# A change to a kernel

A Trainium2 kernel in Tile. Each change is traced through the code before it is run; then its result is given, and at the end why.

## The inputs

From the reference program:

~~~python
D_MODEL = 1024
BATCH = 1
SEQ = 512
DEPTH = 1
N_META = 16
CHUNK = 128
PAD = CHUNK - N_META
RET_HEADS = 4
RET_DK = D_MODEL // RET_HEADS
RET_DV = 2 * RET_DK
SB_HEADS = D_MODEL // 64
SB_DH = 64
D_FF = -(-8 * D_MODEL // (3 * 256)) * 256
ROPE_BASE = 10000.0
NORM_EPS = 1e-6
GN_EPS = 1e-5
PROJ_SPLIT = (
    RET_HEADS * RET_DK,
    RET_HEADS * RET_DK,
    RET_HEADS * RET_DV,
    RET_HEADS * RET_DV,
    SB_HEADS * SB_DH,
    SB_HEADS * SB_DH,
    SB_HEADS * SB_DH,
    D_MODEL,
    D_MODEL,
)
PROJ_WIDTH = sum(PROJ_SPLIT)
HEAD_DIM = 64
MIX_WIDTH = D_MODEL
W_A = MIX_WIDTH // 2
W_B = MIX_WIDTH - W_A
N_HEADS_A = W_A // HEAD_DIM
N_HEADS_B = W_B // HEAD_DIM
CONV_A_WIDTH = 3
CONV_B_WIDTH = 31
IN_PROJ_WIDTH = 3 * W_A + 2 * W_B
D_FF_2 = ((8 * D_MODEL // 3 + 255) // 256) * 256
RMS_EPS = 1e-6
LN_EPS = 1e-5
_drawn_inputs = setup_inputs
def setup_inputs(seed=0):
    out = dict(first_inputs(seed))
    for name, value in second_inputs(seed + 1).items():
        if name != "x":
            out[name + "_2"] = value
    return out
def setup_inputs(seed=0):
    import zlib
    import numpy as np
    out = dict(_drawn_inputs(seed))
    spreads = {}
    factors = {'norm_mix_post': 2.669,
     'norm_ffn_pre': 2.716,
     'norm_ffn_post': 12.965,
     'conv_b_bias_2': 43.416,
     'ln_b_gain_2': 155.24,
     'ln_b_bias_2': 200.0,
     'pre_mix_norm_2': 4.566,
     'post_mix_norm_2': 15.38,
     'pre_ffn_norm_2': 3.675,
     'post_ffn_norm_2': 17.784,
     'meta_tokens_2': 2.678}
    for name, (base, spread) in spreads.items():
        noise = np.random.default_rng([zlib.crc32(name.encode()), seed]).standard_normal(out[name].shape)
        drawn = base * np.exp(spread * noise) if base else spread * noise
        out[name] = __import__('jax').numpy.asarray(drawn.astype(out[name].dtype))
    for name, factor in factors.items():
        out[name] = (out[name] * factor).astype(out[name].dtype)
    return out
~~~

## The kernel

This version passes the check below. Parts that the changes do not touch are left out, as marked.

~~~python
from contextlib import ExitStack
import numpy as np
import concourse.bass as bass
import concourse.tile as tile
from concourse import mybir
from concourse.masks import make_identity
F32 = mybir.dt.float32
F32R = mybir.dt.float32r
BF16 = mybir.dt.bfloat16
AF = mybir.ActivationFunctionType
ALU = mybir.AluOpType
PSUM = bass.MemoryType.PSUM
D = 1024
T = 512
NM = 16
L = T + NM
# ... lines 17 to 55 left out
    for mm in range(4):
# ... lines 57 to 94 left out
def shape_constants():
# ... lines 96 to 104 left out
    s = np.arange(NM)[None, :, None]
    decm = np.exp(log_g * (t + NM - s)) * scale
    mask = np.where(np.arange(128)[None, :] >= np.arange(128)[:, None], -1e30, 0.0)
    return rot, dec.astype(np.float32), decm.astype(np.float32), mask.astype(np.float32)
class Later:
    def __init__(self, engine, deadline, n, ins, fn, after, ring):
        self.engine, self.deadline, self.n, self.ins, self.fn, self.done = engine, deadline, n, ins, fn, False
        self.after, self.ring = after, ring
class Order:
    def __init__(self):
        self.now, self.n, self.tasks = 0.0, 0, []
        self.clock, self.ready, self.used = {}, {}, {}
        self.waiting, self.readers = [], {}
    def op(self, engine, cost, outs, ins):
        t = max([self.clock.get(engine, 0.0)] + [self.ready.get(x.tensor.name, 0.0) + 130.0 for x in ins]) + cost
# ... lines 120 to 122 left out
        for x in outs:
            self.ready[x.tensor.name] = t + (2200.0 if engine == "dma" else 0.0)
    def left(self, *tiles):
        return max(0.0, max(self.ready.get(x.tensor.name, 0.0) for x in tiles) + 100.0 - self.now)
    def need(self, *tiles):
        self.now += self.left(*tiles)
    def spawn(self, gen, delay=0.0):
        t = [self.now + delay, self.n, gen, False]
# ... lines 131 to 141 left out
    def tick(self):
        while True:
            t = self._next()
            if t is None or t[0] > self.now:
# ... lines 146 to 148 left out
    def _advance(self, t):
        t[0] = 1e18
        try:
            d = next(t[2])
            t[0] = self.now + max(d, 1.0)
# ... lines 154 to 156 left out
    def when(self, engine, slack, ins, fn, src=(), into=None, after=0.0, ring=None):
        e = Later(engine, self.now + slack, self.n, ins, fn, after, ring)
        self.n += 1
        self.waiting.append(e)
        for x in src:
# ... lines 162 to 165 left out
    def at(self, e):
        return max([e.after] + [self.ready.get(x.tensor.name, 0.0) + 130.0 for x in e.ins])
    def run(self, e):
        self.waiting.remove(e)
        e.fn()
        e.done = True
    def force(self, entries):
        i = 0
        while i < len(entries):
            if not entries[i].done:
                self.run(entries[i])
            i += 1
    def dispatch(self):
        while True:
            c = [e for e in self.waiting if e.engine == "pe" and self.at(e) <= self.now and (e.ring is None or e.ring.free())]
# ... lines 181 to 183 left out
        for engine in ("act", "vec"):
            while True:
                free = max(self.clock.get(engine, 0.0), self.now)
                if free > self.now + LOOK:
                    break
                c = [e for e in self.waiting if e.engine == engine and self.at(e) <= free + 100.0]
# ... lines 190 to 192 left out
    def until(self, cond):
        while not cond():
            t = self._next()
            self.now = max(self.now, min(t[0] if t else 1e18, self.now + 100.0))
            self.tick()
    def done(self, t):
        self.until(lambda: t[3])
    def finish(self, entries):
        self.until(lambda: all(e.done for e in entries))
class Engine:
    def __init__(self, engine, order, name):
        self.engine, self.order, self.name = engine, order, name
    def cost(self, op, out, ins, kw):
# ... lines 206 to 215 left out
        sb = [x for x in ins if x.tensor.space != PSUM]
# ... lines 217 to 230 left out
class Ring:
    def __init__(self, pool, order, bufs):
        self.pool, self.order, self.bufs, self.live = pool, order, bufs, []
    def tile(self, shape, dt, **kw):
        if len(self.live) == self.bufs:
            old = self.live.pop(0)
            self.order.force(self.order.readers.pop(old, []))
            self.order.now = max(self.order.now, self.order.used.get(old, 0.0) + 100.0)
        t = self.pool.tile(shape, dt, **kw)
        self.live.append(t.tensor.name)
        return t
    def free(self):
        od, live = self.order, self.live
        return len(live) < self.bufs or (all(e.done for e in od.readers.get(live[0], []))
                                         and od.used.get(live[0], 0.0) + 100.0 <= od.now)
class Stream:
    def __init__(self, sync, act, vec, order, raw, pool_hi, pool_lo, src, plan, n_raws):
        self.sync, self.act, self.vec, self.order, self.raw, self.pools, self.src, self.plan = sync, act, vec, order, raw, (pool_hi, pool_lo), src, plan
# ... lines 249 to 251 left out
    def load(self, upto):
        while self.n_raw < min(upto, len(self.plan)):
            t = self.raw.tile([128, 1024], F32, tag="wr", name="wr")
            self.sync.dma_start(out=t, in_=self.src[self.n_raw])
            self.raws[self.n_raw] = t
            self.n_raw += 1
    def split(self, upto, wait=True):
        while self.n_split < min(upto, len(self.plan)):
            self.load(self.n_split + 1)
            n, work = self.n_split, []
            raw = self.raws.pop(n)
# ... lines 263 to 266 left out
            def high(n=n, hi=hi, lo=lo, raw=raw, work=work, slack=slack):
                self.act.activation(hi, raw, AF.Copy)
                self.order.when("vec", slack, (hi,), lambda: low(n, hi, lo, raw), (), work)
            def low(n, hi, lo, raw):
                self.vec.tensor_tensor(lo, raw, hi.bitcast(F32), op=ALU.subtract)
                self.load(n + 1 + self.n_raws)
            self.order.when("act", slack, (raw,), high, (), work)
# ... lines 274 to 279 left out
    def get(self, spec, ahead=2):
        assert self.plan[self.n_got] == spec, (self.plan[self.n_got], spec)
        self.split(self.n_got + 1)
        hi, lo, work = self.parts.pop(self.n_got)
# ... lines 284 to 287 left out
def body(tc, io, plan):
    nc = tc.nc
    with ExitStack() as ctx:
        pers = ctx.enter_context(tc.tile_pool(name="pers", bufs=1))
        rawp = ctx.enter_context(tc.tile_pool(name="rawp", bufs=3))
        whp = ctx.enter_context(tc.tile_pool(name="whp", bufs=4))
        wlp = ctx.enter_context(tc.tile_pool(name="wlp", bufs=4))
        gpool = ctx.enter_context(tc.tile_pool(name="gpool", bufs=2))
        stat = ctx.enter_context(tc.tile_pool(name="stat", bufs=8))
        ctx.enter_context(tc.manual_schedule())
        od = Order()
        act, vec, pool, sync = (Engine(x, od, n) for x, n in (
            (nc.scalar, "act"), (nc.vector, "vec"), (nc.gpsimd, "pool"), (nc.sync, "dma")))
        ws = Stream(sync, act, vec, od, rawp, whp, wlp, io["w"], plan, 3)
        A = slice(None)
        def cs(c0, n):
            return slice(c0, c0 + n)
        def pr(x, *idx):
            return (x[0][idx], x[1][idx])
        def stall(*xs):
            for x in xs:
                if not x.tensor.name.startswith(PARTWISE):
                    od.now = max(od.now, od.ready.get(x.tensor.name, 0.0) + 100.0)
        def mm(out, a, b, start, stop):
            stall(a, b)
            nc.tensor.matmul(out, lhsT=a, rhs=b, start=start, stop=stop)
            od.now += max(107.0, out.shape[-1] / 2.38)
            od.ready[out.tensor.name] = od.now
# ... lines 316 to 319 left out
        def transpose(out, x):
            p = x.shape[0]
            stall(x)
            nc.tensor.transpose(out, x, ident[:p, :p])
            od.now += 107.0
            od.ready[out.tensor.name] = od.now
        def split(hi, lo, src):
            act.activation(hi, src, AF.Copy)
            vec.tensor_tensor(lo, src, hi.bitcast(F32), op=ALU.subtract)
# ... lines 329 to 372 left out
        def when_norm(x, P, g, col0, into, after=0.0):
# ... lines 374 to 398 left out
        def when_split(hi, lo, src, into):
            def high():
                act.activation(hi, src, AF.Copy)
                od.when("vec", STEP, (hi,), lambda: vec.tensor_tensor(lo, src, hi.bitcast(F32), op=ALU.subtract), (src,), into)
            od.when("act", STEP, (src,), high, (src,), into)
        def half(src, g, t, into, then):
            s = small("ssh")
            def square():
                act.activation(t, src, AF.Square, accum_out=s)
                od.when("vec", STEP, (src,), mult, (src, t), into)
            def mult():
                vec.tensor_tensor(t, src, g, op=ALU.mult)
                then(s)
            od.when("act", STEP, (src,), square, (src, t), into)
# ... lines 413 to 431 left out
        def xfeat(spec, P, act=None, act0=NM):
            w = ws.get(spec)
            ps = P.tile([128, 512], F32, tag="mm", name="ps_x")
# ... lines 435 to 440 left out
                ps = P.tile([128, 512], F32, tag="mm", name="ps_l")[:, 0:HALF]
                featT(w, [(ps, HALF * i, HALF)], hT)
                if then:
                    then(i, ps)
                out.append(ps)
            return out
        def zeroed(tp, shape, n):
            ts = [tp.tile(shape, F32R, name="st%d" % i, tag="st%d_%d" % (i, shape[1])) for i in range(n)]
            for t in ts:
                pool.memset(t.bitcast(F32), 0.0)
            return ts
        def stack(t, hi2, lo, src):
            act.activation(t[0:16], src, AF.Copy)
            act.activation(t[hi2:hi2 + 16], src, AF.Copy)
            vec.tensor_tensor(t[lo:lo + 16], src, t[0:16].bitcast(F32), op=ALU.subtract)
        def nat_block(base, emit_x, emit_m, P, amid=None, ahead=2):
            w = []
            for kk in range(2):
                c = ws.get(_blk("w_in", 512 * kk, 4, base, 256), ahead)
                w.append([x.rearrange("p (k c) -> p k c", c=256) for x in c])
            for c in range(4):
                ps = P.tile([128, 512], F32, tag="mm", name="ps_n")
                for k in range(8):
                    od.tick()
                    mm3(ps[:, 0:256], pr(hT, A, k, cs(NM + 128 * c, 128)), pr(w[k // 4], A, k % 4, A), k == 0, k == 7)
                    if amid and k == 4:
                        amid(c)
                emit_x(c, ps[:, 0:256])
            if emit_m is not None:
                ps = P.tile([128, 512], F32, tag="mm", name="ps_m")
                for k in range(8):
                    od.tick()
                    wk = pr(w[k // 4], A, k % 4, A)
                    if k:
                        mm(ps[0:16, 0:256], mst[:, k, 0:16], wk[1], False, False)
                    mm(ps[0:48, 0:256], mst[:, k, :], wk[0], k == 0, k == 7)
                    if not k:
                        mm(ps[0:16, 0:256], mst[:, k, 0:16], wk[1], False, False)
                ma = mwork.tile([16, 256], F32, tag="ma", name="ma")
                act.activation(ma, ps[32:48, 0:256], AF.Copy)
                mb = mwork.tile([16, 256], F32, tag="mb", name="mb")
                vec.tensor_tensor(mb, ma, ps[0:16, 0:256], op=ALU.add)
                emit_m(mb)
        mixer1 = ExitStack()
        mwork = mixer1.enter_context(tc.tile_pool(name="mwork", bufs=1))
        mst = mixer1.enter_context(tc.tile_pool(name="mstp", bufs=1)).tile([128, 8, 48], F32R, name="mst")
        front = ExitStack()
        F = front.enter_context(tc.tile_pool(name="F", bufs=1, side="right"))
        x0 = [F.tile([128, 1024], F32, tag="xin%d" % c, name="xin") for c in range(5)]
        for hf in range(2):
            sync.dma_start(out=x0[0][:, cs(512 * hf, 512)], in_=io["x"][0:128, cs(512 * hf, 512)])
        g = load_g(0)
        ws.load(1)
        sync.dma_start(out=x0[1], in_=io["x"][128:256])
        ws.load(2)
        sync.dma_start(out=x0[2], in_=io["x"][256:384])
        sync.dma_start(out=x0[3], in_=io["x"][384:512])
        sync.dma_start(out=x0[4][:NM], in_=io["meta"])
        maskf = mwork.tile([128, 128], F32, name="maskf")
        sync.dma_start(out=maskf, in_=io["mask"])
        ws.load(3)
        ones = F.tile([128, 512], BF16, name="ones")
        nc.gpsimd.memset(ones, 1.0)
        ident = pers.tile([128, 128], F32, name="ident")
        make_identity(nc, ident)
        mhalf = pers.tile([128, 1], F32, name="mhalf")
        pool.memset(mhalf, -0.5)
        pool.memset(mst.bitcast(F32), 0.0)
        hT_hi = pers.tile([128, 8, L], F32R, name="hT_hi")
        hT_lo = pers.tile([128, 8, L], F32R, name="hT_lo")
        hT = (hT_hi, hT_lo)
        ysb_stack = ExitStack()
        ysb, sgb, sgp = [], {}, []
        def open_ysb():
            p = ysb_stack.enter_context(tc.tile_pool(name="ysbp", bufs=1, side="right"))
            ysb.extend([p.tile([128, 8, 512], F32R, name="ysb_hi"), p.tile([128, 8, 512], F32R, name="ysb_lo")])
            sgp.append(ysb_stack.enter_context(tc.tile_pool(name="sgp", bufs=5, side="right")))
        def gate_b(m, pool):
            ps = xfeat(_feat("w_in", GB + 128 * m), pool)
            sgb[m] = sgp[0].tile([128, 512], F32, tag="sgb", name="sgb")
# ... lines 521 to 528 stand in the diff
                    mm(ps, ones[:, 0:128], ones, True, True)
            vms, aMs = zeroed(SC, [80, 128], 4), zeroed(SC, [80, 512], 2)
            qkv, st = {}, {"heads": 0}
            norms = [pre_norm(x0[c][:P_], P_, g, NM + 128 * c if c < 4 else 0, F, PZ, "z", extra=mst if c == 4 else None, bufs=5)
                     for c, P_ in enumerate((128, 128, 128, 128, NM))]
            def norm_on(c):
                if c < 5:
                    next(norms[c], None)
            def norm_ahead(c):
                norm_on(c + 1)
                norm_on(c + 2)
                norm_on(c + 3)
                if c in (1, 3):
                    ws.ahead((c + 1) // 2)
                if c == 3:
                    front.close()
                    open_ysb()
            warm_up(11)
            norm_on(0)
            norm_on(0)
            ws.split(1)
            norm_on(0)
            warm_up(3)
            norm_on(1)
            ws.split(2)
            norm_on(1)
            norm_on(2)
            od.need(hT_lo)
            def pair(src, slack, into, first, mid, second):
                def run():
                    first()
                    od.when("vec", slack, (mid,), second, (src,), into)
                od.when("act", slack, (src,), run, (src,), into)
            def all_done(entries):
                return all(e.done for e in entries)
            def stage_a(n):
                hd, i = units[n]
                hh = hd % 2
                q, k, klo, _, _ = qkv[hd // 2]
                rows = cs(64 * hh, 64)
                W = NM + 128 * (i + 1)
                be = S.tile([128, L], F32, tag="be", name="be", bufs=4)
                om = S.tile([128, L + 2], F32, tag="om", name="om", bufs=2)
                left = []
                pool.memset(om[:, W:W + 1], 1.0)
                for a0, a1 in ([(0, W)] if W <= 512 else [(HALF, L), (0, HALF)]):
                    z = PZ.tile([128, 512], F32, tag="z", name="z")
                    zz = z[:, 0:a1 - a0]
                    mm(zz, q[hh][:, cs(128 * i, 128)], k[hh][:, a0:a1], True, False)
                    if a1 == W:
                        mm(z[:, W - 128 - a0:W - a0], identb, maskb, False, False)
                    mm(zz, q[hh][rows, cs(128 * i, 128)], klo[rows, a0:a1], False, True)
                    def shares(a0=a0, a1=a1, zz=zz):
                        act.activation(om[:, a0:a1], zz, AF.Sigmoid, scale=-0.125)
                        act.activation(be[:, a0:a1], zz, AF.Sigmoid, scale=0.125)
                        left.append(a0)
                        if 0 in left:
                            od.when("vec", 1500.0, (om,), weigh)
                    od.when("act", 1000.0, (z,), shares, (z,))
                def weigh():
                    back = om[:, 0:W][:, ::-1]
                    vec.tensor_tensor_scan(back, back, back, 1.0, op0=ALU.mult, op1=ALU.bypass)
                    vec.tensor_tensor(be[:, 0:W], be[:, 0:W], om[:, 1:W + 1], op=ALU.mult)
                    bes[n] = be
            def stage_b(n):
                hd, i = units[n]
                be = bes.pop(n)
                if i == 0:
                    st["aT"] = [S.tile([128, 1920], F32R, tag=x, name=x) for x in ("aT_hi", "aT_lo")]
# ... lines 598 to 604 stand in the diff
                n = i + 1
                d = [x[:, 128 * i:128 * i + 384 * n].rearrange("p (j c) -> p j c", c=384)[:, :, 0:128] for x in aT]
                src = tr[:, 0:128 * n].rearrange("p (j c) -> p j c", c=128)
                pair(tr, 1000.0, st["lows"], lambda: act.activation(d[0], src, AF.Copy), d[0],
                     lambda: vec.tensor_tensor(d[1], src, d[0].bitcast(F32), op=ALU.subtract))
                if i == 3:
                    aM = aMs[hd % 2]
                    def two():
                        act.activation(aM[0:16], tm[0:16], AF.Copy)
                        act.activation(aM[32:48], tm[0:16], AF.Copy)
                    pair(tm, 1500.0, st["lows"], two, aM,
                         lambda: vec.tensor_tensor(aM[64:80], tm[0:16], aM[0:16].bitcast(F32), op=ALU.subtract))
                    heads.append((hd, aT, aM, st["lows"]))
            def stage_c(hd, aT):
                p, hh = hd // 2, hd % 2
                _, _, _, v, vm = qkv[p]
                rows = cs(64 * hh, 64)
                av = PA.tile([128, 512], F32, tag="av", name="av")
                def high(j):
                    mm(av[:, 128 * j:], v[:, j, hh].rearrange("p a e -> p (a e)"), aT[0][:, 512 * j:384 * j + 512],
                       j == 0, j == 3)
                def low(j):
                    mm(av[0:64, 128 * j:], v[:, j, hh, 0], aT[1][:, 512 * j:384 * j + 512], False, False)
                high(0), low(0), high(1), low(1), high(2), low(2), low(3)
                mm(av[0:64], vm[:, cs(64 * hh, 64)], aMs[hh], False, False)
                high(3)
                if hh == 0:
                    st["y2"] = S.tile([128, T], F32, tag="y2", name="y2", bufs=1)
                y2 = st["y2"]
                def add():
                    vec.tensor_tensor(y2[rows], y2[rows], av[0:64], op=ALU.add)
                    if hh == 1:
                        pair(y2, 5000.0, adds, lambda: act.activation(ysb[0][:, p], y2, AF.Copy), ysb[0],
                             lambda: vec.tensor_tensor(ysb[1][:, p], y2, ysb[0][:, p].bitcast(F32), op=ALU.subtract))
                pair(av, 2000.0, adds, lambda: act.activation(y2[rows], av[64:128], AF.Copy), y2, add)
                st["heads"] = hd + 1
            units = [(hd, i) for hd in range(16) for i in range(4)]
            heads, bes, adds = [], {}, []
            st["lows"] = []
            def stick(spacing):
                na, nb, started = 0, 0, -1e9
                while st["heads"] < 16:
                    h = heads[0] if heads else None
                    if h and all_done(h[3]) and od.left(h[1][0], h[1][1], h[2]) == 0.0 and PA.free() and all_done(adds):
                        heads.pop(0)
                        stage_c(h[0], h[1])
                    elif nb in bes and od.ready[bes[nb].tensor.name] + 800.0 <= od.now and PR.free() and len(heads) < 2 and (
                            units[nb][1] or all_done(st["lows"])):
                        stage_b(nb)
                        nb += 1
                    elif (na < len(units) and na - nb < 4 and units[na][0] // 2 in qkv and started + spacing <= od.now
                          and PZ.free() and (na < 2 or na - 2 in bes or na - 2 < nb)):
                        started = od.now
                        stage_a(na)
                        na += 1
                    yield 150.0
                od.force(adds)
            maskb = SC.tile([128, 128], BF16, name="maskb")
            vec.tensor_copy(maskb, maskf)
            identb = SC.tile([128, 128], BF16, name="identb")
            vec.tensor_copy(identb, ident)
            stick_task = od.spawn(stick(1850.0))
            vs, lows = {}, {}
            def v_tile(p):
                vs[p] = S.tile([128, 4, 2, 2, 64], F32R, tag="v", name="v", bufs=3), vms[p % 4]
                return vs[p]
            def turn_v(p, vT):
                v, vm = v_tile(p)
                pv = P2.tile([128, 512], F32, tag="mm", name="ps_v")
                for j in range(4):
                    transpose(pv[:, cs(128 * j, 128)], vT[:, cs(NM + 128 * j, 128)])
                src = pv.rearrange("p (j h e) -> p j h e", j=4, h=2)
                lows[p] = []
                pair(pv, 4000.0, lows[p], lambda: act.activation(v[:, :, :, 0, :], src, AF.Copy), v,
                     lambda: vec.tensor_tensor(v[:, :, :, 1, :], src, v[:, :, :, 0, :].bitcast(F32), op=ALU.subtract))
                pm = P2.tile([128, 512], F32, tag="mm", name="ps_v")
                transpose(pm[0:NM, 0:128], vT[:, 0:NM])
                stack(vm, 64, 32, pm[0:NM, 0:128])
            for p in range(8):
                if p >= 2:
                    od.until(lambda: st["heads"] >= 2 * (p - 1))
                if p == 0:
                    v_tile(0), v_tile(1)
                    def emit_x(c, ps):
                        for n in range(2):
                            s = ps[:, cs(128 * n, 128)].rearrange("p (h e) -> p h e", h=2)
                            split(vs[n][0][:, c, :, 0, :], vs[n][0][:, c, :, 1, :], s)
                    def emit_m(m):
                        for n in range(2):
                            stack(vs[n][1], 64, 32, m[:, cs(128 * n, 128)])
                    nat_block(SV, emit_x, emit_m, P2, norm_ahead, 0)
                ps = xfeat(_feat("w_in", SQ + 128 * p), P2)
                if p >= 2:
                    od.done(turning)
                q = [S.tile([128, T], F32R, tag="sq%d" % n, name="sq") for n in range(2)]
                k = [S.tile([128, L], F32R, tag="sk%d" % n, name="sk") for n in range(2)]
                klo = S.tile([128, L], F32R, tag="sklo", name="sklo")
                parts = lows.pop(p, [])
                for n in range(2):
                    a, b = cs(64 * n, 64), cs(64 - 64 * n, 64)
                    pair(ps, 3000.0, parts, lambda ps=ps, a=a, t=q[n]: act.activation(t[a], ps[a], AF.Copy), q[n],
                         lambda ps=ps, a=a, b=b, t=q[n]: vec.tensor_tensor(t[b], ps[a], t[a].bitcast(F32), op=ALU.subtract))
                def half_k(i, ps, k=k, klo=klo, parts=parts):
                    for n in range(2):
                        a, b, c = cs(64 * n, 64), cs(64 - 64 * n, 64), cs(HALF * i, HALF)
                        def low(n=n, a=a, b=b, c=c):
                            vec.tensor_tensor(klo[a, c], ps[a], k[n][a, c].bitcast(F32), op=ALU.subtract)
                            vec.tensor_copy(k[n][b, c], k[n][a, c].bitcast(F32))
                        pair(ps, 2000.0, parts, lambda n=n, a=a, c=c: act.activation(k[n][a, c], ps[a], AF.Copy), k[n], low)
                lfeat(_feat("w_in", SK + 128 * p), P2, half_k)
                def ready(p, x, parts):
                    while not all_done(parts):
                        yield 150.0
                    yield od.left(*x[0], *x[1], x[2])
                    qkv[p] = x
                od.spawn(ready(p, (q, k, klo) + vs[p], parts))
                if 1 <= p < 7:
                    vT = S.tile([128, L], F32, tag="vT", name="vT", bufs=1)
                    lfeat(_feat("w_in", SV + 128 * (p + 1)), P2,
                          lambda i, ps: act.activation(vT[:, cs(HALF * i, HALF)], ps, AF.Copy))
                    turning = od.later(od.left(vT), lambda p=p, vT=vT: turn_v(p + 1, vT))
            for m in range(5):
                gate_b(m, P2)
            od.done(stick_task)
        macc = mixer1.enter_context(tc.tile_pool(name="macc", bufs=1))
        msb = macc.tile([128, 8, 512], F32, name="msb")
        with tc.tile_pool(name="BP", bufs=4, space=PSUM) as BP:
            for m in range(8):
                ps = xfeat(_feat("w_sb_out", 128 * m), BP, act=ysb, act0=0)
                vec.tensor_tensor(msb[:, m], sgb.pop(m), ps, op=ALU.mult)
                if m < 3:
                    gate_b(m + 5, BP)
        ysb_stack.close()
        macc2 = mixer1.enter_context(tc.tile_pool(name="macc2", bufs=1))
# ... lines 739 to 742 left out
        R2 = rp.enter_context(tc.tile_pool(name="R2", bufs=1, space=PSUM))
        RP = rp.enter_context(tc.tile_pool(name="RP", bufs=4, space=PSUM))
        R = rs.enter_context(tc.tile_pool(name="R", bufs=1))
# ... lines 746 to 750 left out
        def rotate(ps1, ps2, dst, c0, s0, n):
# ... lines 752 to 756 left out
            vec.tensor_tensor(ts[0], ts[0], ts[1], op=ALU.subtract)
            act.activation(dst[0][:, 0, cs(s0, n)], ts[0], AF.Copy)
            vec.tensor_tensor(ts[2], ts[2], ts[3], op=ALU.add)
            act.activation(dst[0][:, 1, cs(s0, n)], ts[2], AF.Copy)
            for d in range(2):
                vec.tensor_tensor(dst[1][:, d, cs(s0, n)], ts[2 * d], dst[0][:, d, cs(s0, n)].bitcast(F32),
                                        op=ALU.subtract)
        def scores(q, k, sT, dec, decm):
            for j in (0, 1, 2, 3, -1):
                t0, r = max(j, 0) * 128, (16 if j < 0 else 128)
                k0 = 0 if j < 0 else NM + 128 * j
# ... lines 768 to 778 left out
        def outputs(sT, v, y):
            for i in range(4):
# ... lines 781 to 790 left out
                vec.tensor_scalar(y[:, i], ps, mv[:, 0:1], r, op0=ALU.subtract, op1=ALU.mult)
# ... lines 792 to 803 left out
                ps = RP.tile([128, 512], F32, tag="mm", name="ps_r")
# ... lines 805 to 808 left out
        def ret_first(m, ps):
            act.activation(ret[:, m], ps, AF.Copy)
# ... lines 811 to 813 left out
        for h in range(H_R):
# ... lines 815 to 822 left out
            rotate(ps1, ps2, q, NM, 0, T)
# ... lines 824 to 827 left out
            if h > 0:
                od.done(turned)
# ... lines 830 to 839 left out
            od.done(scored)
# ... lines 841 to 853 left out
            for b in range(2):
                bs = cs(256 * b, 256)
                nat_block(RG + 512 * h + 256 * b, emit_g, None, RP)
                if b == 0:
                    od.done(made)
# ... lines 859 to 866 left out
        od.done(turned)
        rs.close()
        resp = ctx.enter_context(tc.tile_pool(name="resp", bufs=1, side="right"))
        h_res = resp.tile([128, 4, 1024], F32, name="h_res")
        mt_stack, me_stack = ExitStack(), ExitStack()
        mtp = mt_stack.enter_context(tc.tile_pool(name="mtp", bufs=1, side="right"))
        ME = me_stack.enter_context(tc.tile_pool(name="ME", bufs=4))
# ... lines 874 to 876 left out
        def ret_last(m, ps):
            t = ME.tile([128, 512], F32, tag="t", name="tm")
# ... lines 879 to 890 left out
        P = Ring(ctx.enter_context(tc.tile_pool(name="P", bufs=6, space=PSUM)), od, 6)
        PT = Ring(ctx.enter_context(tc.tile_pool(name="PT", bufs=2, space=PSUM)), od, 2)
        NW = ctx.enter_context(tc.tile_pool(name="NW", bufs=2))
        NP, NH = Ring(NW, od, 2), Ring(NW, od, 2)
        late, closers = [], []
        def settle():
            while late:
                od.finish(late.pop(0))
            while closers:
                closers.pop(0)()
        def run_tiles(tiles, first, between={}):
            def prep(n):
# ... lines 903 to 905 left out
                    ps = [P.tile([128, 512], F32, tag="mm", name="ps")[:, 0:HALF] for _ in range(2)]
                    return w, ps, [(ps[0], 0, HALF), (ps[1], HALF, HALF)]
                ps = P.tile([128, 512], F32, tag="mm", name="ps")
                return w, ps, [(ps[:, 0:256], NM, 256), (ps[:, 256:512], NM + 256, 256)]
            while len(late) > 2:
                od.finish(late.pop(0))
            st = []
            for n in range(first):
                st.append(prep(n))
                featT(st[n][0], st[n][2][0:1], hT)
            settle()
            for n in range(first):
                featT(st[n][0], st[n][2][1:2], hT)
                tiles[n][2](st[n][1])
                ws.ahead(min(n + 1, 2))
            for n in range(first, len(tiles)):
# ... lines 922 to 924 left out
                if not tiles[n][1]:
                    outs = [(ps, NM, T)]
                featT(w, outs, hT)
                tiles[n][2](ps)
        def norm_next(g):
            return lambda c, into: when_norm(h_res[:, c], 128, g, NM + 128 * c, into)
        def out_proj(name, act, gi_post, gi_pre, first, ready=None, before=None):
            gpost, gpre = load_g(gi_post), load_g(gi_pre)
            kept = 4 if ready else ws.n_split - ws.n_got
            with tc.tile_pool(name="OW", bufs=8 - kept) as OW:
                for k in range(kept, 8):
                    ws.place[ws.n_got + k] = (OW, OW)
                w, ps, pn, done = [], {}, {}, {}
                k1 = 4 if ready else 8
                def open_ps(c):
                    for hf in range(2):
                        ps[c, hf] = P.tile([128, 512], F32, tag="mm", name="ps_o")
# ... lines 942 to 944 left out
                def close(c, hf):
# ... lines 946 to 949 left out
                    def both(s):
                        done.setdefault(c, []).append(s)
                        if len(done[c]) == 2:
                            finish(c, t, done[c], h_res[:, c], norm_next(gpre), into)
# ... lines 954 to 964 left out
                for c in range(4):
                    if ready:
                        ready(c)
# ... lines 968 to 971 left out
                    elif c >= first:
                        open_ps(c)
                    for hf in range(2):
                        for k in range(0 if c >= first and not ready else k1, 8):
                            step(c, hf, k)
                        close(c, hf)
                    if c == 2:
                        ws.ahead(2 if ready else 4 - kept)
        def ffn(names, gi_post, then, tail=4):
            G = ExitStack()
            gp = G.enter_context(tc.tile_pool(name="G", bufs=1))
# ... lines 983 to 985 left out
            def ftile():
                if "fi" not in hold:
                    hold["fi"] = Ring(fi.enter_context(tc.tile_pool(name="FI", bufs=4, side="right")), od, 4)
# ... lines 989 to 995 left out
            def on_b(f):
                def post(ps):
                    gt = ftile()
                    vec.tensor_tensor(gt, hold.pop(f), ps, op=ALU.mult)
                    act.activation(gT[0][:, f], gt, AF.Copy)
                    od.when("vec", 5000.0, (gT[0],), lambda: vec.tensor_tensor(
                        gT[1][:, f], gt, gT[0][:, f].bitcast(F32), op=ALU.subtract), (gt,), lows)
                return post
            tiles, lows = [], []
# ... lines 1005 to 1008 left out
            od.force(lows)
# ... lines 1010 to 1013 left out
                ps = [P.tile([128, 512], F32, tag="mm", name="ps_o") for _ in range(4)]
# ... lines 1015 to 1043 left out
        def to_block2():
            g = load_g(4)
            xm = NP.tile([128, 1024], F32, tag="pn", name="xm")
            sync.dma_start(out=xm[:NM], in_=io["meta2"])
            late.append([])
            when_norm(xm[:NM], NM, g, 0, late[-1], od.now + 20000.0)
# ... lines 1050 to 1052 left out
        YP = mixer2.enter_context(tc.tile_pool(name="YP", bufs=1))
        Y = (YP.tile([128, 8, T], F32R, name="Y_hi"), YP.tile([128, 8, T], F32R, name="Y_lo"))
        M = mixer2.enter_context(tc.tile_pool(name="M", bufs=1))
        W = mixer2.enter_context(tc.tile_pool(name="MW", bufs=2))
        WZ = Ring(mixer2.enter_context(tc.tile_pool(name="WZ", bufs=3)), od, 3)
# ... lines 1058 to 1068 left out
        conv = {"open": 4, "part": 0, "on": False, "last": None}
        def conv_tap(i, j, first=False, t0=0, n=T):
            w = cp[:, i, 3 + j:4 + j]
            src = gpad[:, i, cs(j + t0, n)]
            dst = z[:, i, cs(t0, n)]
            if first:
                vec.tensor_scalar(dst, src, w, cp[:, i, 34:35], op0=ALU.mult, op1=ALU.add)
            else:
                vec.scalar_tensor_tensor(dst, src, w, dst, op0=ALU.mult, op1=ALU.add)
# ... lines 1078 to 1086 left out
        def next_tap():
            now = (chains, *ends)[conv["part"]]
            i = max((i for i in now if i != conv["last"]), key=lambda i: len(now[i]), default=conv["last"])
            now[i].pop(0)()
            conv["last"] = i
            if not now[i]:
                del now[i]
            if not now and not conv["open"]:
                conv["part"] += 1
                for c in {2: (0, 1), 3: (2, 3)}.get(conv["part"], ()):
                    norm_b(c)
                now = conv["part"] < 3
            conv["on"] = bool(now)
            if now:
                od.when("vec", 1e6, (), next_tap)
        def diagonals():
            DG = dg.enter_context(tc.tile_pool(name="DG", bufs=1, side="right"))
# ... lines 1104 to 1106 left out
            for i, js in on_pe.items():
                wt = [DG.tile([128, 31], F32R, name=n, tag=n + str(i)) for n in ("wt_hi", "wt_lo")]
                act.activation(wt[0], cp[:, i, 3:34], AF.Copy)
                vec.tensor_tensor(wt[1], cp[:, i, 3:34], wt[0].bitcast(F32), op=ALU.subtract)
                for n, j in enumerate(js):
                    for d, w in zip(diag[i], wt):
                        od.when("act", 15000.0, (w,), lambda d=d, w=w, n=n, j=j: act.activation(
                            d[:, n], ident, AF.Copy, scale=w[:, j:j + 1].bitcast(F32)), (), hold2.setdefault(("d", i), []))
        def conv_pe(i):
            def run():
                od.force(hold2.pop(("d", i)) + hold2.pop(("g", i)))
                ps = P.tile([128, 512], F32, tag="mm", name="ps_c")
# ... lines 1119 to 1125 left out
        def norm_b(c):
# ... lines 1127 to 1158 left out
            od.when("pe", STEP, (), first, (), into, od.ready[z.tensor.name] + 130.0, PT)
        hold2, ya = {}, []
        def on_val(i):
            def post(ps):
                for n in range(2):
                    t = W.tile([128, HALF], F32, tag="val", name="val", bufs=4)
                    act.activation(t, ps[n], AF.Copy)
                    hold2["v", i, n] = t
            return post
        def on_gate(i):
            def post(ps):
                for n in range(2):
                    t = W.tile([128, HALF], F32, tag="gate", name="gate")
                    act.activation(t, ps[n], AF.Sigmoid)
                    vec.tensor_tensor(gpad[:, i, cs(14 + HALF * n, HALF)], hold2.pop(("v", i, n)), t, op=ALU.mult)
                if i in on_pe:
                    act.activation(gh[i][0], gpad[:, i], AF.Copy)
                    work = od.when("vec", 2000.0, (gh[i][0],), lambda: vec.tensor_tensor(
                        gh[i][1], gpad[:, i], gh[i][0].bitcast(F32), op=ALU.subtract))
# ... lines 1178 to 1181 left out
        def on_c(i):
            def post(ps):
                for n in range(2):
                    t = W.tile([128, HALF], F32, tag="val", name="cg", bufs=4)
                    act.activation(t, ps[n], AF.Copy)
                    hold2["c", i, n] = t
            return post
        def on_h(i):
            def post(ps):
# ... lines 1191 to 1193 left out
                for n in range(2):
                    vec.tensor_tensor(u[:, cs(HALF * n, HALF)], hold2.pop(("c", i, n)), ps[n], op=ALU.mult)
                def tap(j):
                    w, src = cp[:, i, j:j + 1], u[:, cs(14 + j, T)]
                    if j == 0:
                        vec.tensor_scalar(ca, src, w, None, op0=ALU.mult)
                    else:
                        vec.scalar_tensor_tensor(ca, src, w, ca, op0=ALU.mult, op1=ALU.add)
# ... lines 1202 to 1206 left out
        def on_bg(i):
            def post(ps):
                od.force(ya)
                t = WZ.tile([128, T], F32, tag="zz", name="ya")
                ca = hold2.pop(("ca", i))
                def gate():
                    vec.tensor_tensor(t, ca, ps, op=ALU.mult)
                    od.when("act", 2000.0, (t,), high, (t,), ya)
                def high():
                    act.activation(Y[0][:, i], t, AF.Copy)
                    od.when("vec", 2000.0, (Y[0],), low, (t,), ya)
                def low():
                    vec.tensor_tensor(Y[1][:, i], t, Y[0][:, i].bitcast(F32), op=ALU.subtract)
                    made.add(i)
                od.when("vec", 2000.0, (ca, ps), gate, (ps, t), ya)
            return post
        tiles = []
# ... lines 1224 to 1266 left out
~~~

## The check

Each version is built for the chip and then run in the instruction-level simulator with its race detector on. The run must end, and the outputs must be finite and agree with the reference within bounds. A version can fail by a data race, a semaphore race, a deadlock, NaN or inf, wrong values, a read of memory that it has not written, or a refusal by the build. The simulator fills memory that was never written with NaN and refuses most reads of bytes that still belong to an earlier tile. Tile gives a tile its slot at its first write; tiles of one tag take their slots in the order in which the code first writes them, while other ready work may be reordered; a deadlock over slots is found when the kernel is built. The race detector takes semaphore waits and drains, with what follows from them, as order. Queue order serves between TensorE's matmuls and transposes, except in the row-tile case below; on another engine it does not order a compute instruction's write after an earlier compute instruction's read, whatever the distance. It also counts as data races, when nothing orders them, two engines on one PSUM bank and 32-partition quadrant, reads included; two matmuls from different row tiles of one tiling mode into one bank and quadrant; and two Pool instructions in which different Q7 cores both read or both write the same 16 partitions, the cores being counted from each operand's start partition. A wait on an engine's compute instruction covers its earlier compute instructions. Most reads of SBUF or PSUM bytes last written under another tensor's name are refused, padding included.

## Change 1, to the kernel above

~~~diff
--- before.py
+++ after.py
@@ -521,8 +521,8 @@
             act.activation(sgb[m], ps, AF.Sigmoid)
         with tc.tile_pool(name="S", bufs=2) as S, tc.tile_pool(name="SC", bufs=1) as SC, \
                 tc.tile_pool(name="SZ", bufs=2, space=PSUM) as SZ, tc.tile_pool(name="SP", bufs=1, space=PSUM) as SP, \
-                tc.tile_pool(name="SP2", bufs=3, space=PSUM) as SP2:
-            PA, PR, PZ, P2 = Ring(SP, od, 1), Ring(SP, od, 1), Ring(SZ, od, 2), Ring(SP2, od, 3)
+                tc.tile_pool(name="SP2", bufs=2, space=PSUM) as SP2:
+            PA, PR, PZ, P2 = Ring(SP, od, 1), Ring(SP, od, 2), Ring(SZ, od, 2), Ring(SP2, od, 2)
             def warm_up(n):
                 ps = P2.tile([128, 512], F32, tag="mm", name="ps_w")
                 for _ in range(n):
@@ -598,7 +598,7 @@
                     st["tm"] = SP.tile([128, 512], F32, tag="tm", name="tm")
                     st["lows"] = []
                 aT, tm = st["aT"], st["tm"]
-                tr = PR.tile([128, 512], F32, tag="tr", name="tr")
+                tr = PR.tile([128, 512], F32, tag="tr", name="tr", bufs=2)
                 for j in range(i + 1):
                     transpose(tr[:, cs(128 * j, 128)], be[:, cs(NM + 128 * j, 128)])
                 transpose(tm[0:16, cs(128 * i, 128)], be[:, 0:NM])
~~~

### Trace

1. The hunks, in order.
 - `SP2` pool: 3 to 2 bufs. This is the PSUM tag "mm" used through P2.
 - `Ring(SP, od, 1)` for PR becomes `Ring(SP, od, 2)`, and P2's ring goes from 3 to 2.
 - `tr` gets `bufs=2` in SP, so its tag has two banks.

2. Bank total. Before: SP had av, tm and tr (3), SZ 2, SP2 3, which is 8. After: av 1, tm 1, tr 2, SZ 2, SP2 2, which is 8. Each tile is 512 fp32, one 2 KiB bank, and the Trainium skill's PSUM page gives 8 banks. The space closes.

3. Does a second `tr` let stage_b run too early? At unit (hd,0) the guard is `PR.free() and len(heads) < 2 and (units[nb][1] or all_done(st["lows"]))`. For i = 1..3, of these only PR.free() can hold it. Take i=0 in slot 0, i=1 in slot 1, i=2 back in slot 0. `free()` then demands that the readers of live[0] are done, and both halves of `pair(tr, ...)` are registered with src tr. The copies for different i go to columns starting at 128*i with stride 384, which are disjoint pieces. The ring length 2 matches the tag's 2 bufs.

4. Does `tm` suffer, still having one buffer? It is allocated at i=0 and read only at i=3. Its readers go to `st["lows"]`, and the next i=0 waits for `all_done(st["lows"])`. The read of tm is therefore emitted before the next tm. stage_c also asks for `all_done(h[3])`. This closes at that guard.

5. P2 with two live tiles, in straight code. `xfeat` opens ps_x, and `lfeat` opens two ps_l, one after the other, each filled by `featT` before the next. nat_block opens one tile per c and reads it at once in `emit_x`. The second ps_l now evicts ps_x, after `order.force(order.readers.pop(old, []))`. If the first half of q's pair has not run by then, the second half is registered from within it. Whether it lands in a forced list depends on lines 162 to 165, which are left out. No finding rests on this.

6. P2 from a second task. `turning = od.later(od.left(vT), lambda ...: turn_v(p + 1, vT))` starts a delayed task. turn_v opens two P2 tiles: `pv = P2.tile(...)` and then `pm = P2.tile(...)`. The main flow goes to the next p, runs `ps = xfeat(_feat("w_in", SQ + 128 * p), P2)`, and only afterwards `if p >= 2: od.done(turning)`. The order allows turn_v to run while xfeat is filling ps_x. The body of `featT` is left out, but the same kind of loop in nat_block calls `od.tick()` before each k, and stick's tasks need such ticks to interleave with the projections at all.

7. By hand at p=2, turn_v(2) inside xfeat, old ring of 3. Live is [l0, l1, ps_x]. pv evicts l0 and pm evicts l1. ps_x, in mid-accumulation, stays. Three was exactly the count needed.

8. The same with the ring of 2. At xfeat's tile call live is [l0, l1]; l0 goes, leaving [l1, ps_x]. pv evicts l1, giving [ps_x, pv]. pm evicts ps_x. `readers.pop(old, [])` is empty, because q's pairs are registered only after xfeat returns, and `used` merely moves the modelled clock. Nothing in Ring refuses. `transpose(pm[0:NM, 0:128], ...)` is then emitted, the first write of pm, with both tag slots held by ps_x and pv.

9. ps_x's remaining matmuls and its later act and vec reads come after this transpose in the emitted order, under `tc.manual_schedule()`. pv's deferred reads (slack 4000) also come later: on act they stand behind `stack`'s reads of pm, which wait for this transpose, so pv's slot does not come free first either. The transpose waits for the release of one of the two, and ps_x's release waits for matmuls behind the transpose on TensorE. That is a cycle over slots.

10. Could turn_v always run earlier, in `od.until(lambda: st["heads"] >= 2 * (p - 1))`? There nothing is in flight, and [l0, l1] are simply evicted. But `until` does not tick when its condition already holds. Spacing 1850 gives about 15 us per pair of heads. One p costs roughly 16 us of projection matmuls plus the stick matmuls interleaved with them, near 30 us. Pair p-2 has about a whole iteration to finish, so the condition tends to hold on entry. The delay `od.left(vT)` is only some hundred ns, so the task falls in xfeat's first ticks. There are six turnings (p = 1 to 6), and one such overlap suffices.

11. Last use: `gate_b(m, P2)` for five m reads each tile at once. warm_up's tile is never read. No further trouble appears there.

12. Weighing. Banks and the second `tr` close. The fault is met in turn_v's pm, which evicts a half-accumulated ps_x. The build sees a slot wait that only later instructions can end, so a deadlock is forecast. The remaining doubt is task timing and the unseen bodies of `featT` and `later`.

Verdict before the run: it deadlocks (chance of passing: 14 in 100).

### Result

The version deadlocked.

~~~text
DeadlockException: Deadlock detected!
Tile wr_1427 (needed by I-1428, InstDMACopy from kernel.py::229) is waiting for a slot of tag 'wr' (without tag= or offset=, a tile's tag is its name) of pool 'rawp' (bufs=3); all of that tag's slots are held by wr_1002, wr_1133, wr_1286.
Tile om_1407 (needed by I-1408, InstMemset from kernel.py::229) is waiting for a slot of tag 'om' (without tag= or offset=, a tile's tag is its name) of pool 'S' (bufs=2); all of that tag's slots are held by om_1342, om_1377.
Tile ps_v_1371 (needed by I-1372, InstMatmult from kernel.py::323) is waiting for a slot of tag 'mm' of pool 'SP2' (bufs=2); all of that tag's slots are held by ps_v_1366, ps_x_1354.
If the tiles on a line above must be live at the same time, raise bufs= for their tag or give some of them another tag.
  line 1263, in kernel: with tile.TileContext(nc) as tc:
~~~

## Trying a fix

Steps 7 to 9 found this: ps_v_1371 is turn_v's `pm`, ps_v_1366 its `pv`, ps_x_1354 the accumulating projection; SP2's `bufs=2` is full. The turn must finish before xfeat opens ps_x, and, per step 5, both halves of each `pair` before eviction. The wr and om lines likely follow.

~~~diff
--- before.py
+++ after.py
@@ -694,7 +694,8 @@
                             stack(vs[n][1], 64, 32, m[:, cs(128 * n, 128)])
                     nat_block(SV, emit_x, emit_m, P2, norm_ahead, 0)
-                ps = xfeat(_feat("w_in", SQ + 128 * p), P2)
                 if p >= 2:
                     od.done(turning)
+                od.until(P2.free)
+                ps = xfeat(_feat("w_in", SQ + 128 * p), P2)
                 q = [S.tile([128, T], F32R, tag="sq%d" % n, name="sq") for n in range(2)]
                 k = [S.tile([128, L], F32R, tag="sk%d" % n, name="sk") for n in range(2)]
@@ -712,5 +713,7 @@
                             vec.tensor_copy(k[n][b, c], k[n][a, c].bitcast(F32))
                         pair(ps, 2000.0, parts, lambda n=n, a=a, c=c: act.activation(k[n][a, c], ps[a], AF.Copy), k[n], low)
+                    od.until(P2.free)
                 lfeat(_feat("w_in", SK + 128 * p), P2, half_k)
+                od.finish(parts)
                 def ready(p, x, parts):
                     while not all_done(parts):
~~~

With the turn finished first, pv and pm replace only completed tiles, and the three waits let deferred reads be emitted before their slots are taken again. The second `tr` stays and the PSUM total remains eight banks. The added waits move modelled time and so the interleaving with stick; a fault in that new order, or in the left-out featT, remains possible, but every awaited entry should become ready without later projections. Chance of passing: 80 in 100.

The patched version passed the check.

The pass confirms that finishing the turn before `xfeat` opens `ps_x`, together with the three waits, clears the deadlock; it was not run on a chip. The patch cures the fault. No run tested a hunk alone, so "both halves of each `pair` before eviction" is not proven as a need: it rests on step 5's doubt about left-out lines. Given up are the turn's overlap with that `xfeat` and some copies' overlap with later projections.

## Why change 1 failed

The deciding rule comes from the code and the message: `Ring.tile` forces only registered readers of the tile it evicts, and a slot comes free only after the tile's last use. Under `tc.manual_schedule()` a tile evicted before those uses are emitted blocks its successor for good when one of them stands, on its engine, behind the successor's first write or behind work that waits for it, and no other slot of the tag can come free.

In the passing kernel the third slot protected `ps_x`: `pv` and `pm` evict the two `ps_l` tiles of the `SV` projection, whose copies into `vT` are already emitted.

On a chip. The build stops while the instructions are being ordered, so no program exists and nothing reaches a chip.

The trace in hindsight. Steps 7 to 9 decided it, and the cycle through `ps_x` holds. The recount agrees: 8 banks before and after, six turnings, and 8 units at 1850, about 15 us a pair.

Step 6 rested on the unseen body of `featT`, and step 10 on guessed timing; the result settles that one turning ran while `ps_x` had no registered reader. That did not need mid-accumulation: `turn_v` run inside `od.done(turning)` would meet the same unregistered `ps_x`, since the `pair` calls for q stand after it. The gap of 12 from `ps_x_1354` to `ps_v_1366` makes a half-filled tile likely. The patched version closes both windows by placing `od.done(turning)` before `xfeat`. Step 5's doubt about lists in left-out lines stays open: the patched version waits on those readers, and its pass does not show whether it had to.

To carry over. When a ring shared by a main flow and spawned tasks loses a slot, count the tiles a task opens while the main flow holds one whose readers are not yet registered; the ring forces only registered readers.
